# A change to a kernel

A Trainium2 kernel in Tile. Each change is traced through the code before it is run; then its result is given, and at the end why.

## The inputs

From the reference program:

~~~python
D_MODEL = 1024
BATCH = 1
SEQ = 512
DEPTH = 1
N_MEM = 256
D_FF = 2816
NORM_EPS = 1e-6
NEG_INF = -1e30
FORCE_SCORE = 1e4
NSA_HEADS = 8
NSA_GROUPS = 2
NSA_HPG = NSA_HEADS // NSA_GROUPS
NSA_HEAD_DIM = 64
CMP_BLOCK = 32
CMP_STRIDE = 16
CMP_HIDDEN = 256
SEL_BLOCK = 64
SEL_TOPK = 16
WINDOW = 512
WIN_QBLOCK = 128
SEL_QCHUNK = 16
REL_BUCKETS = 32
REL_MAX_DIST = 128
DN_HEADS = 4
DN_HEAD_DIM = 128
DN_CONV = 4
DN_CHUNK = 64
X_HEADS = 4
X_HEAD_DIM = 128
N_BRANCH = 3
NSA_Q = NSA_HEADS * NSA_HEAD_DIM
NSA_KV = NSA_GROUPS * NSA_HEAD_DIM
DN_W = DN_HEADS * DN_HEAD_DIM
X_W = X_HEADS * X_HEAD_DIM
IN_SPLITS = (NSA_Q, 6 * NSA_KV, 3 * NSA_HEADS, 3 * DN_W, DN_HEADS, DN_HEADS, DN_W, X_W)
IN_WIDTH = NSA_Q + 6 * NSA_KV + 3 * NSA_HEADS + 3 * DN_W + 2 * DN_HEADS + DN_W + X_W
kernel_name = "hybrid_nsa_deltanet_memory_macaron_block"
~~~

The reference program's inputs, by name, type and shape:

~~~text
x: float32 [1, 512, 1024]
mem: float32 [1, 256, 1024]
ffn1_pre_norm: float32 [1, 1024]
ffn1_w_gate: float32 [1, 1024, 2816]
ffn1_w_up: float32 [1, 1024, 2816]
ffn1_w_down: float32 [1, 2816, 1024]
ffn1_post_norm: float32 [1, 1024]
mix_pre_norm: float32 [1, 1024]
w_in: float32 [1, 1024, 3872]
cmp_pos_k: float32 [1, 32, 64]
cmp_pos_v: float32 [1, 32, 64]
cmp_k_w1: float32 [1, 2048, 256]
cmp_k_w2: float32 [1, 256, 64]
cmp_v_w1: float32 [1, 2048, 256]
cmp_v_w2: float32 [1, 256, 64]
rel_bias: float32 [32, 8]
dn_conv_w: float32 [1, 4, 1536]
dn_a_log: float32 [1, 4]
dn_dt_bias: float32 [1, 4]
dn_out_norm: float32 [1, 128]
mem_norm: float32 [1, 1024]
w_mem_kv: float32 [1, 1024, 1024]
w_branch_nsa: float32 [1, 512, 1024]
w_branch_dn: float32 [1, 512, 1024]
w_branch_mem: float32 [1, 512, 1024]
w_branch_gate: float32 [1, 1024, 3072]
w_out: float32 [1, 1024, 1024]
mix_post_norm: float32 [1, 1024]
ffn2_pre_norm: float32 [1, 1024]
ffn2_w_gate: float32 [1, 1024, 2816]
ffn2_w_up: float32 [1, 1024, 2816]
ffn2_w_down: float32 [1, 2816, 1024]
ffn2_post_norm: float32 [1, 1024]
~~~

## The kernel

This version passes the check below. Parts that the changes do not touch are left out, as marked.

~~~python
import contextlib
import math
import numpy as np
import concourse.bass as bass
import concourse.tile as tile
from concourse import mybir
from concourse._compat import with_exitstack
F32 = mybir.dt.float32
F32R = mybir.dt.float32r
BF16 = mybir.dt.bfloat16
I32 = mybir.dt.int32
AF = mybir.ActivationFunctionType
OP = mybir.AluOpType
AX = mybir.AxisListType
P = 128
D = 1024
KT = 8
TB = 4
SEQ = 512
NMEM = 256
DFF = 2816
FT = DFF // P
NH = 8
# ... lines 24 to 30 left out
PRM = {'order': ['i', 'a', 'w', 'c01', 'h01', 'c00', 'c10', 'c02', 'r0', 'h00', 'h02', 'c12', 'k0', 'h10', 'c22', 'l0', 'c11', 'h11', 'h12', 'r1', 'z', 'k1', 'c21', 'l1', 'h22', 'b0', 'c20', 'h21', 'e0', 'r2', 'h20', 'c32', 'd00', 'l2', 'c31', 'h31', 'k2', 'r3', 'c30', 'd01', 'l3', 'b1', 'd02', 'x0', 's00', 'e1', 'd10', 'h32', 'x1', 'd11', 'h30', 's01', 's02', 's03', 'q0', 'p0', 'o0', 'k3', 'p1', 'q3', 'p2', 'p3', 'd12', 's10', 'p4', 'q1', 'p5', 's11', 'p6', 'p7', 's12', 'q2', 'f', 's13', 'o1'], 'dma': {'l': 'sync', 'b': 'sync', 'd': 'scalar', 'c': 'sync', 'r': 'sync'}, 'off': {'h31': 400, 'h00': 20, 'r1': 50, 'h32': 50, 'h11': 200, 'h12': 200, 'd10': 100, 'A01': 100, 'A10': 100, 'A11': 100, 'A20': 100, 'A31': 100, 'A21': 200, 'x0': 20, 'x1': 20, 'C2': 50, 'L': 200, 'S310': 400, 'S001': 20, 'S311': 400, 'A30': 100, 'r0': 400, 'd02': 20, 's11': 50, 'V20': 400, 'l3': 100, 'q1': 20, 'f': 400, 'l1': 20, 'h20': 100, 'h22': 100, 'r3': 50, 'P010': 100, 'y': 100, 'h02': 50, 'S101': 20, 'A00': 100, 'Q0': 50, 'Q1': 50, 'Q2': 50, 'Q3': 50, 'P110': 400, 'V31': 50, 'd01': 200, 'o0': 400, 'p0': 50, 'p1': 50, 'p2': 50, 'p4': 50, 'p5': 50, 'p6': 50, 'p7': 50, 'b1': 20, 'h01': 100, 'M15': 20, 'P201': 400, 'e0': 100, 'e1': 100, 'o1': 20, 'q0': 50, 'q2': 20, 'h21': 20, 'd11': 50, 'p3': 50}, 'ph': 'e', 'po': 'ss', 'xpd': (0, 1, 2), 'order2': ['K1', 'K0', 'B', 'M10', 'C3', 'Q0', 'C0', 'Q1', 'S000', 'S001', 'P001', 'C1', 'P000', 'S010', 'C2', 'S011', 'V00', 'P010', 'S100', 'P011', 'S110', 'Q2', 'V01', 'P100', 'S101', 'W0', 'P101', 'S111', 'Q3', 'M12', 'V10', 'P110', 'S200', 'P111', 'S210', 'V11', 'P200', 'M14', 'S201', 'M15', 'P201', 'S211', 'W1', 'V20', 'P210', 'M11', 'P211', 'V21', 'S301', 'S300', 'W2', 'P301', 'S311', 'P300', 'L', 'M13', 'S310', 'G0', 'V30', 'P310', 'G2', 'M16', 'P311', 'V31', 'W3', 'A00', 'M00', 'M17', 'A01', 'G1', 'U0', 'A10', 'M05', 'A11', 'G3', 'A30', 'A31', 'U1', 'U3', 'M03', 'A20', 'A21', 'U2', 'M07', 'M22', 'M02', 'M20', 'M24', 'M06', 'M27', 'M21', 'M01', 'M26', 'M23', 'M04', 'M25'], 'order0': ['d0', 'p0', 'n0', 't0', 'd1', 'k2', 'k0', 'p2', 'p3', 'k1', 'n1', 'v', 'k3', 't1'], 'order3': ['s2', 's3', 's7', 's6', 's1', 's5', 's0', 's4', 'd01', 'd00', 'g', 'p0', 'd10', 'n0', 't0', 'd11', 'p1', 'n1', 't1'], 't3': (('mm', 'r'), ('e', 's')), 'pool': {'W2': 2, 's13': 3, 'k0': 0, 'k1': 0, 'k2': 0, 'k3': 2, 'p3': 1, 'C0': 0, 'C1': 0, 'C2': 0, 'C3': 2, 'S310': 0, 'L': 3, 'd11': 3, 'p0': 1, 'p1': 1, 'p2': 1, 'p4': 2, 'p5': 1, 'p6': 1, 'p7': 1, 'S311': 0, 'h01': 0, 'h00': 0, 'h02': 0, 'h10': 0, 'h11': 0, 'h12': 0, 'h22': 0, 'h21': 0, 'h20': 0, 'h31': 0, 'h30': 3, 'h32': 0, 'i': 2, 'P011': 2, 'c21': 0, 'd01': 2, 'S000': 0, 'S001': 0, 'S010': 0, 'S011': 0, 'S100': 0, 'S101': 0, 'S110': 0, 'S111': 0, 'S200': 0, 'S201': 0, 'S210': 0, 'S211': 0, 'S300': 0, 'S301': 0, 'M24': 2, 'G2': 2, 'A01': 0, 'M10': 2, 'M15': 2, 'M12': 2, 'M14': 2, 'M13': 2, 'M17': 2, 'M11': 2, 'M16': 2, 'M23': 0, 'M27': 3, 'M01': 2, 'M00': 2, 'M03': 0, 'M07': 2, 'M06': 0, 'M22': 2, 'M04': 2, 'M20': 2, 'M26': 3, 'M02': 0, 'M21': 2, 'M25': 2, 'M05': 2, 'c11': 1, 'o1': 3, 'P000': 2, 'P001': 1, 'P010': 2, 'P100': 2, 'P101': 2, 'P110': 2, 'P111': 2, 'P200': 2, 'P201': 2, 'P210': 2, 'P211': 2, 'P301': 0, 'P300': 2, 'P310': 2, 'P311': 2, 'c12': 0, 'b1': 1, 'x0': 0, 'x1': 0, 'V21': 0, 'c30': 0, 'c01': 0, 'c02': 0, 'c00': 0, 'c10': 0, 'c22': 0, 'c20': 0, 'c31': 0, 'c32': 0, 's01': 3, 'A31': 0, 'd12': 0, 'y': 2, 'G0': 2, 'G1': 2, 'G3': 2, 'U3': 0, 'W3': 2, 'r1': 2, 's12': 3, 'U2': 0, 'Q0': 2, 'Q1': 2, 'Q2': 2, 'Q3': 1, 's00': 3, 's02': 2, 's03': 3, 's10': 3, 's11': 3, 'e1': 2, 'd00': 1, 'U0': 0, 'U1': 0, 'l2': 0}, 'pool3': {'d00': 3, 'd01': 3, 'd10': 3, 'd11': 3, 'p1': 2, 't1': 3, 't0': 3, 's5': 2, 's7': 2, 's1': 2, 's0': 2, 's3': 2, 's6': 2, 's2': 2, 's4': 2, 'q0': 1}, 'pool0': {}, 'off0': {'p3': 20, 'n1': 50, 't1': 100}, 'off3': {'s1': 20, 's5': 200, 'g': 200, 't0': 400}, 'tt': ('e', 's'), 'order_s': ['t00', 'w10', 'w00', 't01', 't02', 'w01', 't03', 'w11', 'R0', 'F000', 'x', 't13', 'F101', 't10', 't11', 'F200', 't12', 'R1', 'c', 'F110', 'F211', 'F011'], 't0': ('e', 's'), 'rs': ((0, 1), (0, 0)), 'ra': (1, 1), 'warm': 8, 'pools': {'F000': 0, 'F101': 2, 'F200': 2, 'F011': 2, 'F110': 2, 'F211': 2, 'w10': 0, 'w11': 0, 't00': 0, 't01': 0, 't02': 0, 't03': 0, 't13': 0, 't10': 0, 't11': 0, 't12': 0, 'w00': 0, 'w01': 0}, 'ptc': 'vvs', 'cva': 'v', 'offs': {'t13': 100, 'R1': 400}, 'vnc': 's', 'sp3': 0, 'hsc': 'vv', 'sf2': 4, 'psc': 'vvvv', 'sp1': 0, 'vbs': 'v', 't1c': 'vs'}
class Body:
    def __init__(self, ctx, tc, a, out, tap):
        self.tc, self.nc, self.a, self.out, self.tap = tc, tc.nc, a, out, tap
        pool = lambda name, **k: ctx.enter_context(tc.tile_pool(name=name, **k))
        self.sp = pool("sp", bufs=2)
        self.cp = pool("cp", bufs=1)
        self.ring, self.ringi = None, 0
        self.nload, self.pool_every = 0, 0
        self.tp = pool("tp", bufs=2)
        self.wp = pool("wp", bufs=1)
        self.wx, self.nx = None, 0
# ... lines 43 to 45 left out
        wm = self.tp.tile([P, 512], BF16, tag="tmpb", bufs=2, name="wm")
# ... lines 47 to 50 left out
        pw = self.bank("o", "warm")
        for _ in range(PRM.get("warm", 10)):
            nc.tensor.matmul(pw, wm[:, :P], wm, start=True, stop=True)
        self.cst = self.cp.tile([P, C_END], F32, name="cst")
        nc.sync.dma_start(self.cst[:, :P], a["consts"][:, :P])
        x = self.load_x(a["x"], tbs=(0, 1))
        self.ident = self.cst[:, C_ID : C_ID + P]
        self.gpre = self.sp.tile([P, 4, KT], F32, name="gpre", bufs=1)
        self.msk = self.sp.tile([P, 9], F32, name="msk", bufs=1)
        nc.sync.dma_start(self.gpre, a["gains_pre"])
        self.x0 = x
        self.dmaq = 0
    def bank(self, tag, name):
        return self.ps.tile([P, 512], F32, tag=tag, bufs=self.BANKS[tag], name=name)
# ... lines 65 to 70 stand in the diff
    WB, WX = (4, 3, 3), (2, 2, 1)
    def wload(self, src, n=512, lo=None):
        nc = self.nc
        wp, (r, h, l) = self.wp, self.WB
        self.nx += 1
        if self.wx is not None and self.nx % 3 == 0:
            wp, (r, h, l) = self.wx, self.WX
        ring = self.ring if self.ring and self.ringi >= 0 else (None, None)
        new = lambda i, tag, dt, bufs: wp.tile([P, n], dt, tag=tag, name=tag, bufs=bufs) if ring[i] is None else ring[i][:, self.ringi % KT]
        raw, hi = new(0, "wraw", F32, r), new(1, "whi", F32R, h)
        if lo is None:
            lo = wp.tile([P, n], F32R, tag="wlo", name="wlo", bufs=l)
        self.ringi += 1
        nc.sync.dma_start(raw, src)
        nc.scalar.copy(hi, raw)
        self.nload += 1
        eng = nc.gpsimd if self.pool_every and self.nload % self.pool_every == 0 else nc.vector
        eng.tensor_tensor(lo, raw, hi.bitcast(F32), op=OP.subtract)
        return hi, lo
# ... lines 90 to 96 left out
    def split(self, hi, lo, src):
        self.nc.scalar.copy(hi, src)
        self.nc.vector.tensor_tensor(lo, src, hi.bitcast(F32), op=OP.subtract)
    def rsqrt(self, ss, n, scale, eps, name):
# ... lines 101 to 103 left out
        v.tensor_scalar(m, ss, float(scale), float(eps), op0=OP.mult, op1=OP.add)
# ... lines 105 to 114 left out
    def norm(self, xs, tbs, spread=False):
# ... lines 116 to 119 left out
            jk = self.tp.tile([P, D], BF16, tag="tmpa", bufs=2, name="junk")
# ... lines 121 to 128 left out
    def transp(self, xs, which, hi, lo, tbs, tags=("e",), ks=range(KT)):
# ... lines 130 to 140 left out
    def normT(self, xs, which, hi, lo, tbs, tags=("e",)):
        self.norm(xs, tbs)
        self.transp(xs, which, hi, lo, tbs, tags)
    def copy(self, eng, out, src):
        (self.nc.scalar.copy if eng == "s" else self.nc.vector.tensor_copy)(out, src)
    def scale(self, eng, out, src, r):
# ... lines 147 to 150 left out
    def rowscale(self, xs, tbs, RB, engs, tag, after=None):
# ... lines 152 to 155 left out
            jk = self.tp.tile([P, D], BF16, tag="tmpa", bufs=2, name="junk")
# ... lines 157 to 163 left out
        dg = self.tp.tile([P, n + 1, P], F32, tag="tmpb", bufs=2, name="dg")
# ... lines 165 to 173 left out
    def pn_tiles(self):
        return [self.cp.tile([P, 4, 512], F32, tag=t, name=t + "pn") for t in ("mth", "mtl")]
    def post_gain(self, gname, f, pool):
        gb = pool.tile([P, 2, 512], F32, tag="gb", name="gb", bufs=1)
        self.nc.sync.dma_start(gb.rearrange("p h d -> p (h d)"), self.a[gname].partition_broadcast(P))
        if f != 1.0:
            self.nc.vector.tensor_scalar(gb, gb, float(f), None, op0=OP.mult)
        return gb
    def postnorm(self, acc, x, gb, sc, tbs, store, tmp, pre=None, s2=None, last=False, spread=False, early=False):
        nc = self.nc
        n = len(tbs)
        pre = pre or {}
        if s2 is None:
            s2 = self.sp.tile([P, 2, n], F32, tag="s2", name="s2")
            self.sumsq(acc[0], s2, 0, n)
        else:
            s2 = s2[:, :, tbs[0] % s2.shape[2] :][:, :, :n]
        def gain(h):
            for i in range(n):
                if (h, i) not in pre:
                    t = pre[h, i] = tmp()
                    nc.vector.tensor_tensor(t, acc[h][i], gb[:, h], op=OP.mult)
        if last or early:
            gain(0)
        self.sumsq(acc[1], s2, 1, n)
# ... lines 199 to 201 left out
        nc.vector.tensor_tensor(ss, s2[:, 0], s2[:, 1], op=OP.add)
        if last:
            gain(1)
        r = self.rsqrt(ss, n, sc * sc / D, EPS, "rp")
# ... lines 206 to 209 left out
        for i, b in enumerate(tbs):
            for h in range(2):
                c = slice(h * 512, h * 512 + 512)
                if spread:
                    nc.scalar.activation(pre[h, i], pre[h, i], AF.Copy, scale=r[:, i : i + 1])
                    nc.gpsimd.tensor_tensor(x[b][:, c], x[b][:, c], pre[h, i], op=OP.add)
                else:
                    nc.vector.scalar_tensor_tensor(x[b][:, c], pre[h, i], r[:, i : i + 1], x[b][:, c], op0=OP.mult, op1=OP.add)
                if last:
# ... lines 219 to 246 stand in the diff
        n = 4 * len(ws)
        for k in range(n):
            wh, wl = ws[k // 4]
# ... lines 250 to 267 stand in the diff
            for k in range(kts - lag, kts):
                mm(i, k)
    def load_x(self, src, x=None, after=None, tbs=range(TB)):
        if x is None:
            ts = [self.tp.tile([P, 2, D], F32, tag=t, name=t, bufs=1) for t in ("xa", "xb")]
            x = [ts[b // 2][:, b % 2] for b in range(TB)]
        for b in tbs:
            i = self.nc.sync.dma_start(x[b], src[b * P : (b + 1) * P])
            if after is not None:
                self.order(i, after)
        return x
# ... lines 279 to 281 left out
    def xt(self):
        return (self.cp.tile([P, KT, SEQ], F32R, tag="xth", name="xth"),
                self.cp.tile([P, KT, SEQ], F32R, tag="xtl", name="xtl"))
    def mem_norm(self):
        mh = self.cp.tile([P, KT, NMEM], F32R, tag="mth", name="mth")
        ml = self.cp.tile([P, KT, NMEM], F32R, tag="mtl", name="mtl")
        xm = self.tp.tile([P, 2, D], F32, tag="xa", name="xm", bufs=1)
        self.nc.sync.dma_start(xm, self.a["mem"].rearrange("(b p) d -> p b d", p=P))
        self.normT([xm[:, 0], xm[:, 1]], 2, mh, ml, (0, 1))
        return mh, ml
    def mem_k(self, h, mh, ml, d):
        p = self.prod_fm(self.wload2(self.a["mem_k"][h]), mh, ml, slice(0, NMEM))
        self.mem_out(p, d[0][:, h * NMEM : (h + 1) * NMEM])
    def mem_out(self, p, d):
        t = self.tp.tile([P, 512], F32, tag="tmpb", name="mkv", bufs=2)[:, : p.shape[1]]
        self.nc.scalar.copy(t, p)
        self.nc.sync.dma_start(d, t)
    def mem_v(self, mh, ml, d):
        pv = [self.mm("pmv0"), self.mm("pmv1")]
        for k in range(KT):
            wh, wl = self.wload(self.a["mem_v"][0, k])
            for b in range(2):
                t = slice(b * P, b * P + P)
                self.mm3(pv[b], mh[:, k, t], ml[:, k, t], wh, wl, k == 0, k == KT - 1)
        for b in range(2):
            self.mem_out(pv[b], d[1][:, b * 512 : (b + 1) * 512])
    def tm_prod(self, wname, n, uh, ul):
        ps = [self.bank(t, "ptm") for t in ("mm", "mm", "o", "r")]
        for k in range(KT):
            wh, wl = self.wload(self.a[wname][k], n)
# ... lines 312 to 329 left out
    def dn_scalars(self, sm, mp):
# ... lines 331 to 334 left out
        sg = mp.tile([P, TB, 28], F32, name="sg28")
# ... lines 336 to 339 left out
        xa, na, mx, e, z, z2, pl = (t(s) for s in ("xa", "na", "mx", "spe", "spz", "spz2", "spp"))
# ... lines 341 to 357 left out
        gb = mp.tile([P, 32], F32, name="gbt")
        pg = self.bank("e", "pgc")
# ... lines 360 to 385 left out
    T4 = [P, TB, P]
# ... lines 387 to 389 left out
    def dn_head(self, h, s, y, sc, dp, d):
        nc, v, te = self.nc, self.nc.vector, self.nc.tensor
        beta = sc[2]
        T4, psb = self.T4, self.psb
# ... lines 394 to 417 left out
        T = (dp if s else self.da).tile(T4, F32, tag="qkT"[s::2], name="qkT"[s::2], bufs=4 if s else 1)
# ... lines 419 to 423 left out
    def dn_rows(self, h, sc, d):
        nc, g = self.nc, self.nc.gpsimd
        sg, gc, beta, nbg, dr = sc
# ... lines 427 to 435 left out
    def dn_lt(self, h, d, dp):
        nc, v, g, te = self.nc, self.nc.vector, self.nc.gpsimd, self.nc.tensor
# ... lines 438 to 461 left out
    def dn_subst(self, h, dp):
# ... lines 463 to 468 left out
        B = self.da.tile([NB, 2, 16, 16], F32, tag="Bi", name="Bi", bufs=1)
# ... lines 470 to 483 left out
    def dn_double(self, h, st, Dc, dp):
        nc, v, g, te = self.nc, self.nc.vector, self.nc.gpsimd, self.nc.tensor
        T4, psb = self.T4, self.psb
# ... lines 487 to 495 left out
    def dn_level(self, h, k, st, dp):
        nc, v, te = self.nc, self.nc.vector, self.nc.tensor
        T4, psb = self.T4, self.psb
# ... lines 499 to 504 left out
        for i in range(2):
            p = psb("s", "pt1")[:, :, :64]
            T1.append(dp.tile(T4, F32, tag="T1", name="T1", bufs=2))
# ... lines 508 to 531 left out
    def dn_states(self, h, n, st, nbg, dp, R):
        nc, v, te = self.nc, self.nc.vector, self.nc.tensor
# ... lines 534 to 536 left out
        ps, po, S = R["p"], R["o"], R["S"]
# ... lines 538 to 542 left out
        for i in range(2):
            te.matmul(ps[i][:, 1], st[h + i]["DT"][:, n], st[h + i]["vb"][:, n], start=True, stop=True)
            vns.append(dp.tile([P, P], F32, tag="vn", name="vn", bufs=4))
            (nc.scalar.copy if PRM.get("vnc", "s") == "s" else v.tensor_copy)(vns[i], ps[i][:, 1])
        S2 = [None, None]
        for i in range(2) if n < 3 else ():
            te.matmul(ps[i][:, 2], st[h + i]["kd"][:, n], vns[i], start=True, stop=True)
            S2[i] = dp.tile([P, P], F32, tag="S", name="S", bufs=4)
            if n:
                v.scalar_tensor_tensor(S2[i], S[i], st[h + i]["gl"][:, n : n + 1], ps[i][:, 2], op0=OP.mult, op1=OP.add)
            else:
                v.tensor_copy(S2[i], ps[i][:, 2])
        for i in range(2):
            if n:
                te.matmul(po[i][:, n], st[h + i]["qdT"][:, n], S[i], start=True, stop=False)
            te.matmul(po[i][:, n], st[h + i]["QK"][:, n], vns[i], start=not n, stop=True)
        R["S"] = S2
    def dn_out(self, h, po, zg, oh, ol, dp):
        nc, v, te = self.nc, self.nc.vector, self.nc.tensor
# ... lines 562 to 566 left out
        r = self.rsqrt(ss.rearrange("p i n -> p (i n)"), 2 * TB, 1.0 / P, EPS, "dor")
        for i in range(2):
            on = dp.tile(self.T4, F32, tag="on", name="on", bufs=2)
            pt = self.psb(("r", "o")[i], "pot")
            for n in range(TB):
                v.scalar_tensor_tensor(on[:, n], po[i][:, n], r[:, i * TB + n : i * TB + n + 1], zg[:, n, h + i], op0=OP.mult, op1=OP.mult)
                te.transpose(pt[:, n], on[:, n], self.ident)
            pt = pt.rearrange("p n d -> p (n d)")
# ... lines 575 to 586 stand in the diff
        n = self.RR // 16
        def part(i):
# ... lines 589 to 599 stand in the diff
            else:
                nc.sync.dma_start(dc[:, c], rp[::16])
        return dt, dc, part
    def tbl(self, dt, h, pool):
        t = pool.tile([P, SEQ], F32, tag="tbl", name="tbl", bufs=3)
        f = dt[h].rearrange("p x -> (p x)")
        n = self.RR
        for o in range(0, P, n):
            self.nc.sync.dma_start(t[o : o + n], bass.AP(tensor=f.tensor, offset=f.offset + 127 - o, ap=[[RL - 1, n], [1, SEQ]]))
        return t
    def cmp_bias(self, dc, src, op_):
        CB = op_.tile([P, TB, 4, 2, 32], F32, name="CB")
        for a in range(8):
            o = dc.offset + 7 - a
            self.nc.sync.dma_start(src[16 * a : 16 * a + 16], bass.AP(tensor=dc.tensor, offset=o, ap=[[NJ, 16], [16 * NJ, NH], [1, 56]]))
# ... lines 615 to 617 left out
    def cmp_in(self, which, uh, ul, cm):
# ... lines 619 to 621 left out
        X = cm.tile([P, 16, 2, 32], F32, name=f"X{which}")
        nc.gpsimd.memset(X, 0.0)
        p = self.prod_fm(self.wload2(self.a["w_cmp"][which]), uh, ul)
        for par in range(2):
            q = slice(64 * par, 64 * par + 64)
            for g in range(2):
                ev = p[64 * g : 64 * g + 64].rearrange("p (c m r) -> p m c r", m=8, r=2)
                for hf in range(2):
                    nc.vector.tensor_tensor(X[q, 8 * hf : 8 * hf + 8, g, :31], ev[:, :, hf : hf + 31, par],
                                            pos[q, 8 * hf : 8 * hf + 8, None].to_broadcast([64, 8, 31]), op=OP.add)
# ... lines 632 to 725 left out
    def nsa_soft(self, i, g, br, A, K, tb, sg, ap_):
        nc, v, te = self.nc, self.nc.vector, self.nc.tensor
# ... lines 728 to 746 left out
    def nsa_pt(self, Pm, ap_):
        nc, v, te = self.nc, self.nc.vector, self.nc.tensor
        PT = ap_.tile([P, 1280], F32, tag="PT", name="PT", bufs=2)
        for bank, kbs in enumerate(((0,), (1, 3), (2,))):
# ... lines 751 to 756 left out
            dst = PT[:, bank * 512 : bank * 512 + o]
            (nc.scalar.copy if PRM.get("ptc", "svs")[bank] == "s" else v.tensor_copy)(dst, pt[:, :o])
        return PT
    def nsa_pv(self, i, br, po, pts, vt):
        te = self.nc.tensor
# ... lines 762 to 767 left out
    def mem_soft(self, h, pr, mq, kT, PT, ap_):
        nc, v, te = self.nc, self.nc.vector, self.nc.tensor
# ... lines 770 to 784 left out
        pt = self.bank("s", "pmt")
        for kb in range(2):
            for q in range(2):
                te.transpose(pt[:, (2 * kb + q) * P : (2 * kb + q + 1) * P], Pm[:, q, kb * P : kb * P + P], self.ident)
        nc.scalar.copy(PT[:, :, pr * 256 : pr * 256 + 256], pt.rearrange("p (k q) -> p k q", k=2))
    def mem_pv(self, h, PT, vt, oh, ol):
        p = self.bank("r", "pmo")
        for kb in range(2):
            self.nc.tensor.matmul(p, vt[:, kb, h * P : h * P + P], PT[:, kb], start=kb == 0, stop=kb == 1)
        self.split(oh[:, h], ol[:, h], p)
    def merge_tile(self, br, j, uh, ul, oh, ol, mg, first):
        nc, v = self.nc, self.nc.vector
        pg = self.prod_fm(self.wload2(self.a["w_gate"][br * 8 + j]), uh, ul)
        t = self.tp.tile([P, SEQ], F32, tag="tmpa", bufs=2, name="tg")
        nc.scalar.activation(t, pg, AF.Tanh, scale=0.5)
        pp = self.prod_fm([self.wload(self.a["w_br"][br, j])], oh, ol)
        if first:
            return v.scalar_tensor_tensor(mg[:, j], t, 1.0, pp, op0=OP.add, op1=OP.mult)
        t2 = self.tp.tile([P, SEQ], F32, tag="tmpb", bufs=2, name="tg2")
        v.scalar_tensor_tensor(t2, t, 1.0, pp, op0=OP.add, op1=OP.mult)
        return nc.gpsimd.tensor_tensor(mg[:, j], mg[:, j], t2, op=OP.add)
    def tasks(self, task, order, pool0="", key=""):
        for t in order:
            off = PRM.get("off" + key, {}).get(t, 0)
            self.pool_every = PRM.get("pool" + key, {}).get(t, 2 if pool0 and t[0] not in pool0 else 0)
            with contextlib.ExitStack() as x:
                if off:
                    x.enter_context(self.tc.high_priority(offset=off))
                task[t[0]](*map(int, t[1:]))
    def run(self):
# ... lines 815 to 831 stand in the diff
            task = {
                "t": feat,
                "w": lambda i, c: pre[i].append(self.wload(a["ffn1_" + "gu"[i]][0][:, c * 512 : c * 512 + 512])),
                "x": lambda: self.load_x(a["x"], x, tbs=(2, 3)),
                "c": consts,
# ... lines 837 to 874 stand in the diff
        self.wx = None
        with tc.tile_pool(name="mx", bufs=1) as mp:
            big = self.tp.tile([P, 2 * D], F32, tag="xb", name="big", bufs=1)
            zg = self.tp.tile([P, TB, 4, P], F32, tag="xa", name="zg", bufs=1)
            odh = self.cp.tile([P, 4, SEQ], F32R, tag="mth", name="odh")
            odl = self.cp.tile([P, 4, SEQ], F32R, tag="mtl", name="odl")
            vt = big[:, :1024].rearrange("p (b c) -> p b c", b=TB)
            qT = [mp.tile([P, SEQ], F32, name=f"qT{i}") for i in range(4)]
            self.cw = mp.tile([P, 12, 4], F32, name="cw")
            self.dnog = mp.tile([P, 1], F32, name="dnog")
            def proj(dst, w, scale=1.0):
                p = self.prod_fm(self.wload2(w), uh, ul)
                nc.scalar.activation(dst, p, AF.Copy, scale=scale)
            with tc.tile_pool(name="cm", bufs=1) as cmp_, tc.tile_pool(name="da", bufs=1) as self.da, tc.tile_pool(name="dn", bufs=1) as dp:
                st, ys, Xs, R, E, sc = [{} for _ in range(4)], {}, {}, [{}, {}], {}, []
# ... lines 890 to 893 left out
                task = {
                    "i": lambda: E.update(sm=self.in_vs(uh, ul, mp, vt)),
                    "w": small,
                    "a": lambda: sc.extend(self.dn_scalars(E["sm"], mp)),
                    "z": lambda: self.in_z(uh, ul, zg),
                    "c": conv,
                    "h": lambda h, s: self.dn_head(h, s, ys[h, s], sc, dp, st[h]),
                    "r": lambda h: self.dn_rows(h, sc, st[h]),
                    "l": lambda h: self.dn_lt(h, st[h], dp),
                    "k": lambda h: self.dn_qk(h, st[h], dp),
                    "b": lambda i: R[i].update(Dc=self.dn_subst(2 * i, dp)),
                    "e": lambda i: self.dn_double(2 * i, st, R[i]["Dc"], dp),
                    "d": lambda i, k: self.dn_level(2 * i, k, st, dp),
# ... lines 907 to 915 left out
                sg = sc[0]
                self.tap("odh", odh)
            with tc.tile_pool(name="at", bufs=1) as ap_:
# ... lines 919 to 922 left out
                with tc.tile_pool(name="at2", bufs=1) as a2:
# ... lines 924 to 941 left out
                    def out(i):
                        q = slice(64 * (i % 2), 64 * (i % 2) + 64)
                        te = nc.tensor
                        te.matmul(E["po"], vbd[q], PTc[q, i // 2], start=False, stop=True, skip_group_check=True)
                        self.split(onh[:, i], onl[:, i], E["po"])
                    def mem_q(h):
                        E["G", h] = a2.tile([P, SEQ], F32, tag="mq", name="mq", bufs=2)
                        proj(E["G", h], a["w_mq"][h])
                    def mem_s(h, pr):
                        if pr == 0:
                            E["A", h] = a2.tile([P, 2, SEQ], F32, tag="PT", name="PTm", bufs=2)
                        self.mem_soft(h, pr, E["G", h], mkT, E["A", h], a2)
                    def mem_o(h):
                        if not om:
                            om.extend(self.cp.tile([P, 4, SEQ], F32R, tag=t, name="o" + t) for t in ("mth", "mtl"))
                        self.mem_pv(h, E["A", h], mvt, *om)
                    def merge(br, j):
                        src = ((onh, onl), (odh, odl), om)[br]
                        E["mark"] = self.merge_tile(br, j, uh, ul, *src, mg, j not in done)
                        done.add(j)
                    task = {
                        "K": lambda br: E.update({("K", br): self.k_stack(br, uh, ul, a2)}),
                        "M": merge, "B": bias_cmp, "L": load_mem,
                        "C": lambda qb: self.cmp_probs(qb, qT, kbd, E["CB"], sg, PTc, a2),
                        "Q": lambda i: E.update({("Q", i): self.q_stack(i, qT)}),
                        "S": soft, "V": pv, "W": out, "G": mem_q, "A": mem_s, "U": mem_o,
                        "P": lambda i, br, g: E.update({("P", i, br, g): self.nsa_pt(E.pop(("S", i, br, g)), a2)}),
                    }
                    self.pool_every = 2
                    self.tasks(task, PRM["order2"], "M")
                    mark = E["mark"]
                    self.pool_every = 0
                with tc.tile_pool(name="mo", bufs=1) as ap2:
                    self.tap("mg", mg)
                    mgh = ap2.tile([P, KT, SEQ], F32R, name="mgh")
                    mgl = ap2.tile([P, KT, SEQ], F32R, name="mgl")
                    x = self.load_x(dx1, after=mark)
# ... lines 979 to 986 stand in the diff
                        self.down_half(mgh, mgl, "w_out", KT, (2 * i, 2 * i + 1), accs[i][h], h)
                    def gain():
                        E["gb"] = self.post_gain("mix_post", 1.0, ap2)
                    def sums(i):
                        E["s", i] = self.sp.tile([P, 2, 2], F32, tag="s2", name="s2")
                        self.sumsq(accs[i][0], E["s", i], 0, 2)
                    def post(i):
                        t = (2 * i, 2 * i + 1)
                        self.postnorm(accs[i], x, E["gb"], 0.5, t, dx2, lambda: next(pres), E.get(("pre", i)), E.get(("s", i)))
                    task = {
                        "s": lambda j: self.split(mgh[:, j], mgl[:, j], mg[:, j]),
                        "d": down, "g": gain, "q": sums, "p": post,
                        "n": lambda i: self.rowscale(x, (2 * i, 2 * i + 1), RB, (PRM.get("sp3", 0) >> i & 1,) * 2, PRM["t3"][i][0]),
                        "t": lambda i: self.transp(x, 3, xh, xl, (2 * i, 2 * i + 1), PRM["t3"][i]),
                    }
# ... lines 1002 to 1022 stand in the diff
            (tbs, acc), (_, c) = parts
            self.postnorm(acc, x, gb, 1.0, tbs, self.out, tmp, last=True)
            for i in range(2):
                self.postnorm([c[0][i : i + 1], c[1][i : i + 1]], x, gb, 1.0, (2 + i,), self.out, tmp, last=True, spread=i == 0)
def host_layout(i):
    def wA(w):
        k, f = w.shape
# ... lines 1030 to 1035 left out
    a["mem"] = i["mem"][0]
    for n in (1, 2):
        a[f"ffn{n}_g"] = wA(i[f"ffn{n}_w_gate"][0])
        a[f"ffn{n}_u"] = wA(i[f"ffn{n}_w_up"][0])
        a[f"ffn{n}_d"] = wB(i[f"ffn{n}_w_down"][0])
        a[f"ffn{n}_post"] = i[f"ffn{n}_post_norm"][0]
    pre = [i["ffn1_pre_norm"][0], i["mix_pre_norm"][0], i["mem_norm"][0], i["ffn2_pre_norm"][0]]
    a["gains_pre"] = np.stack([g.reshape(KT, P).T for g in pre], axis=1)
# ... lines 1044 to 1049 left out
    a["w_vs"] = vs.reshape(KT, P, 288)
# ... lines 1051 to 1053 left out
    a["mem_k"] = wA(i["w_mem_kv"][0][:, :512])
# ... lines 1055 to 1088 left out
    a["masks"] = m
    return {k: np.ascontiguousarray(v) for k, v in a.items()}
@with_exitstack
def layer(ctx, tc, a, out, tap):
    Body(ctx, tc, a, out, tap).run()
TAPS = None
def kernel(**inputs):
    import concourse.bacc as bacc
# ... lines 1097 to 1103 stand in the diff
    out = nc.dram_tensor("out_0_dram", (SEQ, D), F32, kind="ExternalOutput").ap()
    def tap(name, t, shape=None):
        if TAPS is None or (TAPS and name not in TAPS):
            return
        o = nc.dram_tensor(f"tap_{name}", shape or t.shape, F32, kind="ExternalOutput").ap()
        nc.gpsimd.dma_start(o, t.bitcast(F32) if t.dtype != F32 else t)
    with tile.TileContext(nc) as tc:
        layer(tc, args, out, tap)
    r = run_bass_kernel_spmd(nc, [arrays], core_ids=[0])
    return r.results[0]["out_0_dram"].reshape(1, SEQ, D)
~~~

## The check

Each version is built for the chip and then run in the instruction-level simulator with its race detector on. The run must end, and the outputs must be finite and agree with the reference within bounds. A version can fail by a data race, a semaphore race, a deadlock, NaN or inf, wrong values, a read of memory that it has not written, or a refusal by the build. The simulator fills memory that was never written with NaN and refuses most reads of bytes that still belong to an earlier tile. Tile gives a tile its slot at its first write; tiles of one tag take their slots in the order in which the code first writes them, while other ready work may be reordered; a deadlock over slots is found when the kernel is built.

## Change 1, to the kernel above

~~~diff
--- before.py
+++ after.py
@@ -65,6 +65,8 @@
     BANKS = dict(mm=2, e=2, s=2, r=1, o=1)
     def mm(self, name="pmm"):
         return self.bank("mm", name)
+    def bank4(self, i):
+        return [self.bank(t, "acc_" + t) for t in (("mm", "mm", "o", "r"), ("e", "e", "s", "s"))[i]]
     def bank8(self):
         b = lambda t: self.bank(t, "acc_" + t)
         return [b("mm"), b("mm"), b("o"), b("r")], [b("e"), b("e"), b("s"), b("s")]
@@ -219,28 +221,128 @@
                     nc.sync.dma_start(store[b * P : (b + 1) * P, c], x[b][:, c])
             if not last:
                 nc.sync.dma_start(store[b * P : (b + 1) * P], x[b])
-    def ffn_up(self, n, xh, xl, RB, fp, split_f):
-        Hh = fp.tile([P, FT, SEQ], F32R, name="Hh")
-        Hl = fp.tile([P, FT, SEQ], F32R, name="Hl")
-        for t in (slice(0, 256), slice(256, 512)):
-            for f in range(split_f):
-                self.ffn_tile(n, f, t, xh, xl, RB, Hh, Hl, ("o", "r") if f % 2 else ("mm", "mm"))
-        for f in range(split_f, FT):
-            self.ffn_tile(n, f, slice(0, 512), xh, xl, RB, Hh, Hl)
-        return Hh, Hl
-    def ffn_tile(self, n, f, t, xh, xl, RB, Hh, Hl, tags=("mm", "mm"), pre=None):
+    def ffn_tile(self, n, f, t, xh, xl, RB, H, banks=None, tags=("mm", "mm"), pre=None):
         nc = self.nc
         w = t.stop - t.start
-        pg, pu = self.bank(tags[0], "pg")[:, :w], self.bank(tags[1], "pu")[:, :w]
+        pg, pu = banks or (self.bank(tags[0], "pg")[:, :w], self.bank(tags[1], "pu")[:, :w])
         for i, (p, nm) in enumerate(((pg, "g"), (pu, "u"))):
             self.prod_fm(pre[i] if pre else self.wload2(self.a[f"ffn{n}_{nm}"][f]), xh, xl, t, p)
         sg = self.tp.tile([P, SEQ], F32, tag="tmpa", bufs=2, name="sg")[:, :w]
         nc.vector.tensor_tensor(sg, pg, RB[:, t], op=OP.mult)
         nc.scalar.activation(sg, sg, AF.Silu)
         nc.gpsimd.tensor_tensor(sg, sg, RB[:, t], op=OP.mult)
-        hf = self.tp.tile([P, SEQ], F32, tag="tmpb", bufs=2, name="hf")[:, :w]
-        nc.vector.tensor_tensor(hf, sg, pu, op=OP.mult)
-        self.split(Hh[:, f, t], Hl[:, f, t], hf)
+        nc.vector.tensor_tensor(H[:, f, t], sg, pu, op=OP.mult)
+    OFFW = 48
+    T_B11, T_B21, T_B22, T_T1, T_T2, T_T3, T_T4 = range(7)
+    S_A11, S_A12, S_A22, S_S3, S_S1, S_S4, S_S2 = range(7)
+    def fast_set(self, tiles):
+        n, o = 7 * 512, self.OFFW
+        h, l = tiles if len(tiles) > 1 else (tiles[0], tiles[0][:, n:])
+        return [x[:, o : o + n].rearrange("p (q c) -> p q c", q=7) for x in (h, l)]
+    def fast_tokens(self, xh, xl, RB, hi, lo, room):
+        nc, v = self.nc, self.nc.vector
+        T4 = [P, 4, 256]
+        b11, b21, b22, t1, t2, t3, t4, b12 = f = [room[:, 2 * i : 2 * i + 2].rearrange("p a (b t) -> p (a b) t", t=256) for i in range(8)]
+        def quarter(dst, i, j, neg=False):
+            c = (slice(None), slice(4 * i, 4 * i + 4), slice(256 * j, 256 * j + 256))
+            nc.gpsimd.tensor_tensor(dst, xh[c].bitcast(F32), xl[c].bitcast(F32), op=OP.add)
+            rb = RB[:, None, 256 * j : 256 * j + 256].to_broadcast(T4)
+            if neg:
+                v.scalar_tensor_tensor(dst, dst, -1.0, rb, op0=OP.mult, op1=OP.mult)
+            else:
+                v.tensor_tensor(dst, dst, rb, op=OP.mult)
+        def split(i):
+            nc.scalar.copy(hi[:, i], f[i])
+            v.tensor_tensor(lo[i], f[i], hi[:, i].bitcast(F32), op=OP.subtract)
+        def one():
+            quarter(b12, 0, 1)
+            quarter(b11, 0, 0, True)
+            v.tensor_tensor(t1, b12, b11, op=OP.add)
+            quarter(b22, 1, 1)
+            v.tensor_tensor(t3, b12, b22, op=OP.subtract)
+            quarter(b21, 1, 0)
+        def two():
+            split(0)
+            v.tensor_tensor(t2, b22, t1, op=OP.subtract)
+            split(5)
+            v.tensor_tensor(t4, b21, t2, op=OP.subtract)
+            split(4)
+        def three():
+            for i in (1, 3, 6, 2):
+                split(i)
+        return [[(hi[:, i], lo[i]) for i in range(7)], one, two, three]
+    def fast_load(self, n, f, S, X):
+        nc, v = self.nc, self.nc.vector
+        hi, lo = S
+        q, s = X
+        g, u = self.a[f"ffn{n}_g"][f], self.a[f"ffn{n}_u"][f]
+        add = lambda *x: v.tensor_tensor(*x, op=OP.add)
+        nc.sync.dma_start(q[:, 0], g[:, :512])
+        nc.sync.dma_start(q[:, 3], u[:, :512])
+        nc.sync.dma_start(q[:, 2], u[:, 512:])
+        nc.sync.dma_start(q[:, 1], g[:, 512:])
+        for i in range(3):
+            nc.scalar.copy(hi[:, i], q[:, i])
+        add(s, q[:, 3:4].to_broadcast([P, 2, 512]), q[:, 0:3:2])
+        add(q[:, 3], s[:, 1], q[:, 0])
+        v.tensor_tensor(lo[:, :3], q[:, :3], hi[:, :3].bitcast(F32), op=OP.subtract)
+        add(q[:, 2], q[:, 3], q[:, 1])
+        for i, (x, c) in enumerate(((s, slice(3, 5)), (q[:, 2:], slice(5, 7)))):
+            for j in (1, 0) if i else (0, 1):
+                nc.scalar.copy(hi[:, c.start + j], x[:, j])
+            v.tensor_tensor(lo[:, c], x, hi[:, c].bitcast(F32), op=OP.subtract)
+    def fast_tile(self, f, S, T, banks, s7, H):
+        nc, v, te = self.nc, self.nc.vector, self.nc.tensor
+        hi, lo = S
+        a, q7, g, u = banks
+        a, q7, u = a[:, :256], q7[:, :256], u[:, :256]
+        def prod(out, w, t, start=False):
+            th, tl = T[t]
+            for k in range(4):
+                c = slice(k * P, k * P + P)
+                wh, wl = hi[:, w, c], lo[:, w, c]
+                m = lambda x, y, **kw: te.matmul(out, x, y, skip_group_check=True, **kw)
+                m(wh, th[:, k], start=start and k == 0, stop=False)
+                m(wl, th[:, k], start=False, stop=False)
+                m(wh, tl[:, k], start=False, stop=k == 3)
+        prod(a, self.S_A11, self.T_B11, True)
+        nc.scalar.activation(g[:, :256], a, AF.Copy, scale=-1.0)
+        prod(q7, self.S_S3, self.T_T3, True)
+        prod(a, self.S_S2, self.T_T2)
+        nc.scalar.copy(u, a)
+        prod(g[:, :256], self.S_A12, self.T_B21)
+        nc.scalar.copy(s7, q7)
+        prod(a, self.S_S1, self.T_T1)
+        nc.scalar.activation(g[:, 256:], a, AF.Copy, scale=-1.0)
+        prod(u, self.S_A22, self.T_T4)
+        up = self.tp.tile([P, SEQ], F32, tag="tmpb", bufs=2, name="up")
+        v.tensor_tensor(up[:, 256:], a, s7, op=OP.add)
+        v.tensor_tensor(up[:, :256], u, s7, op=OP.add)
+        prod(g[:, 256:], self.S_S4, self.T_B22)
+        sg = self.tp.tile([P, SEQ], F32, tag="tmpa", bufs=2, name="sg")
+        nc.scalar.activation(sg, g, AF.Silu)
+        v.tensor_tensor(H[:, f], sg, up, op=OP.mult)
+    def fast_phase(self, n, f0, xh, xl, RB, H, st):
+        sets = [self.fast_set([st.tile([P, 2 * 7 * 512 + 64], F32R, name="fset")])]
+        hi = st.tile([P, 7, 4, 256], F32R, name="thi")
+        quads = [st.tile([P, 4, 512], F32, name=f"fq{i}") for i in range(2)]
+        sums = st.tile([P, 2, 512], F32, name="fs")
+        s7 = [st.tile([P, 256], F32, name=f"s7{i}") for i in range(2)]
+        lo = [p.tile([P, 2, 4, 256], F32R, tag=t, name="t" + t, bufs=1) for p, t in ((self.tp, "xa"), (self.tp, "xb"), (self.cp, "mth"), (self.cp, "mtl"))]
+        T, *steps = self.fast_tokens(xh, xl, RB, hi, [lo[i // 2][:, i % 2] for i in range(7)], H[:, FT - 16 :])
+        steps[0]()
+        banks = [[self.bank(t, "s" + t) for t in ("mm", "r" if i else "o", "e", "s")] for i in range(2)]
+        for i in range(2):
+            self.ffn_tile(n, f0 + i, slice(0, SEQ), xh, xl, RB, H, banks[i][2:])
+            steps[1 + i]()
+        self.fast_load(n, f0 + 2, sets[0], (quads[0], sums))
+        sets.append(self.fast_set([self.cp.tile([P, KT * SEQ], F32R, tag=g, name="f" + g) for g in ("xth", "xtl")]))
+        self.fast_load(n, f0 + 3, sets[1], (quads[1], sums))
+        for f in range(f0 + 2, FT):
+            i = f % 2
+            self.fast_tile(f, sets[i], T, banks[i], s7[i], H)
+            if f + 2 < FT:
+                self.fast_load(n, f + 2, sets[i], (quads[i], sums))
     def prod_fm(self, ws, xh, xl, t=slice(0, 512), p=None):
         if p is None:
             p = self.mm("pfm")[:, : t.stop - t.start]
@@ -250,18 +352,19 @@
             c = slice((k % 4) * P, (k % 4) * P + P)
             self.mm3(p, wh[:, c], wl[:, c], xh[:, k, t], xl[:, k, t], k == 0, k == n - 1)
         return p
-    def down(self, Hh, Hl, wname, kts, tbs, acc):
-        for h in range(2):
-            self.down_half(Hh, Hl, wname, kts, tbs, acc[h], h)
-    def down_half(self, Hh, Hl, wname, kts, tbs, acc, h, lor=()):
+    def hsplit(self, H, Hh, Hl, k, t):
+        self.split(Hh[:, k], Hl[:, k], H[:, k, t])
+    def down_half(self, Hh, Hl, wname, kts, tbs, acc, h, lor=(), step=None, t0=0):
         lag = len(lor) and len(lor) + 1
         ws = {}
         def mm(i, k):
-            t = slice(tbs[i] * P, tbs[i] * P + P)
+            t = slice(tbs[i] * P - t0, tbs[i] * P - t0 + P)
             self.mm3(acc[i], Hh[:, k, t], Hl[:, k, t], *ws[k], k == 0, k == kts - 1)
         for k in range(kts):
             lo = lor[k - kts + lag - 1] if k > kts - lag else None
             ws[k] = self.wload(self.a[wname][h, k], lo=lo)
+            if step:
+                step(k)
             for i in range(1 if k >= kts - lag else len(tbs)):
                 mm(i, k)
         for i in range(1, len(tbs)):
@@ -575,12 +678,12 @@
             nc.scalar.activation(oh[:, h + i], pt, AF.Copy, scale=self.dnog)
             v.scalar_tensor_tensor(ol[:, h + i], pt, self.dnog, oh[:, h + i].bitcast(F32), op0=OP.mult, op1=OP.subtract)
     RR = 64
-    def bias_table(self, fp):
+    def bias_table(self, room):
         nc = self.nc
         rb = self.sp.tile([33, NH], F32, name="rb", bufs=1)
         nc.gpsimd.memset(rb[32:33], NEG)
         nc.sync.dma_start(rb[:32], self.a["rel_bias"])
-        rw = fp.tile([33, NH, 16], F32, name="rw")
+        rw = room[:33, 8, :128].rearrange("p (h r) -> p h r", h=NH)
         nc.gpsimd.tensor_copy(rw, rb[:, :, None].to_broadcast([33, NH, 16]))
         dt = self.dr.tile([NH, self.RR, RL], F32, name="dtb")
         dc = self.dr.tile([NH, 16 * NJ], F32, name="dtc")
@@ -589,11 +692,11 @@
             o, w = ((0, RL), (RL, 16 * NJ))[i // 2]
             w = w // 2
             c = slice(i % 2 * w, i % 2 * w + w)
-            oneh = fp.tile([33, w], F32, tag="oneh", name="oneh", bufs=2)
+            oneh = room[:33, 2 * i, :w]
             nc.sync.dma_start(oneh, self.a["onehot"][:, o + c.start : o + c.stop])
-            p = self.bank("e", "prb")[:, :w]
+            p = self.bank("or"[i % 2], "prb")[:, :w]
             nc.tensor.matmul(p, rw.rearrange("p h r -> p (h r)"), oneh, start=True, stop=True)
-            rp = fp.tile([P, w], F32, tag="rp", name="rp", bufs=2)
+            rp = room[:, 2 * i + 1, :w]
             nc.vector.tensor_copy(rp, p)
             if i < 2:
                 nc.sync.dma_start(dt[:, :, c].rearrange("h (r q) x -> (h r) q x", q=n), rp[:, None, :].to_broadcast([P, n, w]))
@@ -815,17 +918,17 @@
         nc, tc, a = self.nc, self.tc, self.a
         dx1 = self.dr.tile([SEQ, D], F32, name="dx1")
         dx2 = self.dr.tile([SEQ, D], F32, name="dx2")
-        with tc.tile_pool(name="wx1", bufs=1) as self.wx, tc.tile_pool(name="f1", bufs=1) as fp:
+        with tc.tile_pool(name="f1", bufs=1) as fp, contextlib.ExitStack() as x1:
             x = self.x0
             xh, xl = self.xt()
-            RB = fp.tile([P, SEQ], F32, tag="gb", name="RB", bufs=1)
-            H = [fp.tile([P, FT, SEQ], F32R, name="H" + c) for c in "hl"]
+            RB = self.cp.tile([P, SEQ], F32, name="RB")
+            H = fp.tile([P, FT, SEQ], F32, name="H")
             pre, last = {0: [], 1: []}, {}
             def feat(i, k):
                 last[i] = self.transp(x, 0, xh, xl, (2 * i, 2 * i + 1), PRM["t0"], (2 * k, 2 * k + 1))
             def tile(f, i, tags):
                 t = slice(256 * i, 256 * i + 256) if i < 2 else slice(0, 512)
-                self.ffn_tile(1, f, t, xh, xl, RB, *H, (("mm", "mm"), ("o", "r"))[tags], None if f or i else pre)
+                self.ffn_tile(1, f, t, xh, xl, RB, H, None, (("mm", "mm"), ("o", "r"))[tags], None if f or i else pre)
             def consts():
                 nc.sync.dma_start(self.cst[:, P:], a["consts"][:, P:])
                 nc.sync.dma_start(self.msk, a["masks"])
@@ -837,38 +940,51 @@
                 "R": lambda i: self.rowscale(x, (2 * i, 2 * i + 1), RB, PRM["rs"][i], "es"[i], PRM["ra"][i] and last.get(i)),
                 "F": tile,
             }
-            self.tasks(task, PRM["order_s"], key="s")
-            self.pool_every = 0
-            for f in range(int(max(t[1] for t in PRM["order_s"] if t[0] == "F")) + 1, FT):
-                tile(f, 2, 0)
-                if f == 6:
-                    dt, dc, part = self.bias_table(fp)
-                    part(0)
-                elif f in (10, 14, 18):
-                    part(f // 4 - 1)
-            mh, ml = self.mem_norm()
-            b4, c4 = self.bank8()
-            acc = [[b4[:2], b4[2:]], [c4[:2], c4[2:]]]
-            lor = [fp.tile([P, 512], F32R, tag=t, name="lor", bufs=2) for t in ("oneh", "oneh", "rp")]
+            with tc.tile_pool(name="wx0", bufs=1) as self.wx:
+                self.tasks(task, PRM["order_s"], key="s")
+                self.pool_every = 0
+                f0 = int(max(t[1] for t in PRM["order_s"] if t[0] == "F")) + 1
+                dt, dc, part = self.bias_table(H[:, 6:])
+                for i in range(4):
+                    part(i)
+                while f0 % 2:
+                    tile(f0, 2, 0)
+                    f0 += 1
+            self.wx = None
+            with tc.tile_pool(name="st1", bufs=1) as st:
+                self.fast_phase(1, f0, xh, xl, RB, H, st)
+            dw = x1.enter_context(tc.tile_pool(name="dw1", bufs=1))
+            self.wx = x1.enter_context(tc.tile_pool(name="wx1", bufs=1))
+            Hh, Hl = (dw.tile([P, FT, 256], F32R, name="H" + c) for c in "hl")
+            mem, acc = [], []
+            lor = [dw.tile([P, 512], F32R, tag="lor", name="lor", bufs=3) for _ in range(3)]
             tmp = lambda: self.tp.tile([P, 512], F32, tag="tmpb", bufs=2, name="pn")
             dmkv = self.dr.tile([2, P, 1024], F32, name="dmkv")
-            x = self.load_x(a["x"])
             uh, ul = self.xt()
-            gb = self.post_gain("ffn1_post", 0.5, fp)
+            gb = self.post_gain("ffn1_post", 0.5, dw)
             def post(b):
                 i = b // 2
                 tbs = (b,) if i else (0, 1)
                 self.postnorm([h[b % 2 : b % 2 + len(tbs)] for h in acc[i]], x, gb, 1.0, tbs, dx1, tmp, early=i)
             def down(i):
+                def step(k):
+                    self.hsplit(H, Hh, Hl, k, slice(256 * i, 256 * i + 256))
+                    if k == 4 and not i:
+                        mem.extend(self.mem_norm())
                 for h in range(2):
-                    self.down_half(*H, "ffn1_d", FT, (2 * i, 2 * i + 1), acc[i][h], h, lor if i and h else ())
+                    if not h:
+                        b4 = self.bank4(i)
+                        acc.append([b4[:2], b4[2:]])
+                    self.down_half(Hh, Hl, "ffn1_d", FT, (2 * i, 2 * i + 1), acc[i][h], h, lor if i and h else (), None if h else step, 256 * i)
+                if not i:
+                    self.load_x(a["x"], x)
             task = {
                 "d": down,
                 "p": post,
                 "n": lambda i: self.norm(x, (2 * i, 2 * i + 1), bool(PRM.get("sp1", 0) >> i & 1)),
                 "t": lambda i: self.transp(x, 1, uh, ul, (2 * i, 2 * i + 1), (("mm", "r"), ("e", "s"))[i]),
-                "k": lambda h: self.mem_k(h, mh, ml, dmkv),
-                "v": lambda: self.mem_v(mh, ml, dmkv),
+                "k": lambda h: self.mem_k(h, *mem, dmkv),
+                "v": lambda: self.mem_v(*mem, dmkv),
             }
             self.tasks(task, PRM["order0"], key="0")
             self.pool_every = 0
@@ -979,8 +1095,7 @@
                     self.ring = (ap2.tile([P, KT, SEQ], F32, name="woraw"), None)
                     b4, c4 = self.bank8()
                     accs = [[b4[:2], b4[2:]], [c4[:2], c4[2:]]]
-                    *pres, RB = [t[:, i] for t in self.pn_tiles() for i in range(4)]
-                    pres = iter(pres + pres[:1])
+                    pres = iter([t[:, i] for t in self.pn_tiles() for i in range(4)])
                     xh, xl = self.xt()
                     E = {}
                     def down(i, h):
@@ -1002,21 +1117,34 @@
                     self.tasks(task, PRM["order3"], key="3")
                     self.ring = None
                     self.pool_every = 0
-        with tc.tile_pool(name="wx2", bufs=1) as self.wx, tc.tile_pool(name="f2", bufs=1) as fp:
-            H = self.ffn_up(2, xh, xl, RB, fp, PRM.get("sf2", 3))
+        with tc.tile_pool(name="f2", bufs=1) as fp, contextlib.ExitStack() as x1:
+            H = fp.tile([P, FT, SEQ], F32, name="H")
+            n = PRM["sf2"]
+            with tc.tile_pool(name="wx2", bufs=1) as self.wx:
+                for t in (slice(0, 256), slice(256, 512)):
+                    for f in range(n):
+                        self.ffn_tile(2, f, t, xh, xl, RB, H, None, ("o", "r") if f % 2 else ("mm", "mm"))
+            self.wx = None
+            with tc.tile_pool(name="st2", bufs=1) as st:
+                self.fast_phase(2, n, xh, xl, RB, H, st)
+            dw = x1.enter_context(tc.tile_pool(name="dw2", bufs=1))
+            self.wx = x1.enter_context(tc.tile_pool(name="wx3", bufs=1))
+            Hh, Hl = (dw.tile([P, FT, 256], F32R, name="H" + c) for c in "hl")
             x = self.load_x(dx2)
             b4, c4 = self.bank8()
             self.ring = (self.cp.tile([P, KT, SEQ], F32, tag="xth", name="ringr"), self.cp.tile([P, KT, SEQ], F32R, tag="xtl", name="ringh"))
             self.ringi = -6
             parts = (((0, 1), [b4[:2], b4[2:]]), ((2, 3), [c4[:2], c4[2:]]))
-            lor = fp.tile([P, 3, 512], F32R, name="lor")
+            lor = dw.tile([P, 3, 512], F32R, name="lor")
             lor = [lor[:, i] for i in range(3)]
             lo4 = self.cp.tile([P, 4, 512], F32R, tag="mtl", name="lo4")
             lor += [lo4[:, i] for i in range(4)]
             for tbs, acc in parts:
                 for h in range(2):
-                    self.down_half(*H, "ffn2_d", FT, tbs, acc[h], h, lor if h and tbs[0] else ())
-            gb = self.post_gain("ffn2_post", 0.5, fp)
+                    t0 = tbs[0] * P
+                    step = (lambda k: self.hsplit(H, Hh, Hl, k, slice(t0, t0 + 256))) if h == 0 else None
+                    self.down_half(Hh, Hl, "ffn2_d", FT, tbs, acc[h], h, lor if h and t0 else (), step, t0)
+            gb = self.post_gain("ffn2_post", 0.5, dw)
             pre = self.cp.tile([P, 4, 512], F32, tag="mth", name="pre")
             pre = iter([pre[:, i % 4] for i in range(8)])
             tmp = lambda: next(pre)
@@ -1097,7 +1225,7 @@
     from concourse.bass_utils import run_bass_kernel_spmd
     inputs = {k: np.asarray(v) for k, v in inputs.items()}
     arrays, args = {}, {}
-    nc = bacc.Bacc("TRN2", target_bir_lowering=False, num_devices=1)
+    nc = bacc.Bacc("TRN2", target_bir_lowering=False, num_devices=1, dynamic_dma_scratch_size=2048)
     for name, v in host_layout(inputs).items():
         arrays[f"in_{name}_dram"] = v
         args[name] = nc.dram_tensor(f"in_{name}_dram", v.shape, mybir.dt.from_np(v.dtype), kind="ExternalInput").ap()
~~~

### Trace

1. Hunks in order.
- `bank4`: four PSUM banks of tags mm, mm, o, r or e, e, s, s.
- `ffn_up` removed; `ffn_tile` writes one fp32 `H[:, f, t]`. New `fast_set`, `fast_tokens`, `fast_load`, `fast_tile`, `fast_phase`: a seven-product block scheme using tags xa, xb, mth, mtl, xth, xtl, scratch `H[:, FT-16:]` and eight banks.
- `hsplit`; `down_half` gains `step` and `t0`.
- `bias_table`: `rw`, `oneh`, `rp` become views of H; bank tag "o" or "r".
- FFN1: RB moves to cp; pools wx0, st1, dw1, wx1; `mem_norm` moves into `step`; x is reloaded into the old tiles.
- Mixer: `pres` has eight views and RB is reused.
- FFN2: the same scheme with pools wx2, st2, dw2, wx3.
- DMA scratch becomes 2048 bytes.

2. Is the algebra right? `q0=g[:, :512]=A11`, `q1=A12`, `q2=u[:, 512:]=A22`, `q3=u[:, :512]=A21`.
- `s0=A21+A11`, which is S3. `s1=A21+A22`, which is S1. `q3=s1+A11` is S2. `q2=S2+A12` is S4, written after `lo[:, :3]` has read A22.
- Slots 3, 4, 5, 6 hold S3, S1, S4, S2, matching the constants.
- `b11=-B11`, `t1=B12-B11`, `t3=B12-B22`, `t2=B22-B12+B11`, `t4=B21-t2`.
- Starting from `a=-A11B11`, `g0=A11B11+A12B21` is C11.
- `a+S2T2` is copied to u. In `u+A22T4+S3T3`, the A11 terms are -B11 + (B22-B12+B11) + (B12-B22) = 0. The A21 terms give B11 and the A22 terms give B21, which is C21.
- The third value of `a` has A11 terms B22-B12, A21 terms B22, A22 terms B22. Adding s7 gives A21B12+A22B22, which is C22. The negation plus S4·B22 gives A11B12+A12B22, which is C12.

The arithmetic holds. RB is already inside the tokens, so Silu needs no further scale.

3. Do the ScalarE seeds survive? `prod(g[:, :256], ...)`, `prod(u, ...)` and `prod(g[:, 256:], ...)` use `start=False` on data that ScalarE wrote. The Trainium skill, "PSUM — Partial Sum Buffer", states that ScalarE writes leave the written-bits alone. A matmul without first_mm therefore adds only where a bit is set, and the page warns that a nonzero seed is unsafe otherwise.
- `g, u = banks[i][2:]`, tags e and s, are first written by `ffn_tile(..., slice(0, SEQ), ..., banks[i][2:])`. That is a full 128×512 group, and it sets every bit.
- In `fast_tile`, `start=True` goes only to `a` (mm) and `q7` (o or r), which are separate tiles in separate banks.
- The eight banks take mm 2, o 1, r 1, e 2, s 2, exactly `BANKS`. All stay live to the last trip.

The bits stay set and the seeds are added to. The mid-group reads of `a` are ordinary dependencies on a tracked tile.

4. Loop indices.
- FFN1: the highest F index is 2, so f0=3. `tile(3, 2, 0)` makes f0=4, and the plain tiles are 4 and 5. Columns 0–2 get both halves from F000/F011, F101/F110, F200/F211.
- The fast trips run f=6 (set 0), f=7 (set 1), f=13 (set 1, loads 15), f=19 (loads 21), and f=20, 21 with no load.
- FFN2: n=4 gives the same parity.
- `fset` holds 7232 floats. The lo view spans 3584+48 to 7216, and the hi view ends at 3632. Set 1 ends at 3632 of 4096.

All of these are in range.

5. The scratch in H. `room=H[:, 6:]` holds eight pairs, rows 6..21. Every `f[i]` is written in `one` or `two` before its split: t2 and t4 in `two`, with `split(6)` in `three`. The plain tiles write rows 4 and 5, outside the room. `H[:, 6]` is overwritten after the splits in code order, on one tracked tile.

`bias_table` uses rows 6..14 (`oneh` at 0, 2, 4, 6; `rp` at 1, 3, 5, 7; `rw` at 8) before `one`, each written before it is read. The values RL and NJ are left out. The unchanged `bank(...)[:, :w]` already bounds w by 512.

6. Tags xa and xb in FFN1. This is the new danger. `x = self.x0` comes from `load_x`, which makes `ts` with tags xa and xb, `bufs=1`. The old line `x = self.load_x(a["x"])` made fresh tiles after the up phase. It is removed, and the new line is `self.load_x(a["x"], x)` at the end of `down(0)`. With `x` given, `if x is None` is skipped, so the DMA writes the original tiles. They are then read by `postnorm`, `norm` and `transp` (tasks p0, n0, t0, through t1).

A tile is released after all its accessors, so the original xa and xb tiles now live to the end of FFN1's down phase. Between their first use and that reload:
- `fast_phase` makes `lo` tiles on `(self.tp, "xa")` and `(self.tp, "xb")` with `bufs=1`. `split(0)` writes `lo[0][:, 0]`, on tag xa.
- `step(4)` calls `mem_norm`, whose `xm` has `tag="xa", bufs=1`.

Can "txa" get a slot? The only slot of tag xa is held by the original tile. Its release waits on `postnorm`, which reads `acc`. `acc` comes from `down_half`, which reads Hh, split from `H[:, 6..21]`. Those rows come from `fast_tile`, whose `m(wh, tl[:, k])` for T_B11 reads `lo[0]`, and that needs the slot. The same cycle holds for xb: `split(2)` and `split(3)` write `lo[1]`, and p2 and p3 read `x[2]` and `x[3]`. These are data dependencies, so no reordering breaks them. This is a cycle over slots, found at build.

7. The other tags.
- xth and xtl: set 1 follows the last reads of xh and xl (`one` and the two plain tiles). `uh, ul` are first written in t0, after the last fast tile.
- mth and mtl: the token lo tiles end with the fast phase, before `mem_norm`.
- FFN2: the old x is last read in the mixer's transposes, and `x = self.load_x(dx2)` makes fresh tiles after `fast_phase`, so there is no cycle.
- `pres`: two postnorms take 2×2 each, 8 in all, matching eight views.
- The e and s tiles of `bank4(1)` are first written in d1, after `mem_norm` has used e.

8. Space in KiB per partition, in the fast phase. st takes 28.25+28+16+4+2 = 78.25 and H takes 44. wp takes 20. tp takes at least 16+8+4 = 28. cp takes 32+16+2 = 50, plus cst. That is about 220.25 plus cst and sp.

The Trainium skill, "SBUF — State Buffer", gives 224 KiB, so 222 remain after the 2 KiB scratch. In bytes this is 225536 of about 227,200, with tmpa counted at [P, D] bf16 = 2048 bytes ×2. Correcting tp: tmpa is 4096 and tmpb is 4096, so tp = 24576 and the total is 221440, leaving about 5,700 for cst and sp. `C_END` is left out, so the total cannot be closed.

9. Engine legality. GpSimd operands are all SBUF. Each VectorE add in `fast_tile` reads one PSUM input (`a` or `u`) with `s7` in SBUF. ScalarE's PSUM writes are fp32. F32R tiles are written by ScalarE and VectorE only, and the DMAs land in F32 `quads`.

10. Weighing. The algebra, the bit state and the indices close. The space margin is thin and undetermined, so a refusal for space is possible. The slot cycle of step 6 is certain on every schedule: the original x tiles are kept alive across later `bufs=1` tiles of the same tags that they depend on. The forecast is a deadlock found at build.

Verdict before the run: it deadlocks (chance of passing: 5 in 100).

### Result

The version deadlocked.

~~~text
DeadlockException: Deadlock detected!
Tile txa_827 (needed by I-927, InstTensorTensor from kernel.py::256) is waiting for a slot of tag 'xa' of pool 'tp' (bufs=1); all of that tag's slots are held by xa_88.
Tile txb_828 (needed by I-1014, InstTensorTensor from kernel.py::256) is waiting for a slot of tag 'xb' of pool 'tp' (bufs=1); all of that tag's slots are held by xb_89.
Tile whi_2876 (needed by I-2879, InstTensorCopy from kernel.py::87) is waiting for a slot of tag 'whi' (without tag= or offset=, a tile's tag is its name) of pool 'wp' (bufs=3); all of that tag's slots are held by whi_2820, whi_2834, whi_2862.
Tile wraw_3024 (needed by I-3027, InstDMACopy from kernel.py::86) is waiting for a slot of tag 'wraw' (without tag= or offset=, a tile's tag is its name) of pool 'wp' (bufs=4); all of that tag's slots are held by wraw_2875, wraw_2968, wraw_2982, wraw_3010.
If the tiles on a line above must be live at the same time, raise bufs= for their tag or give some of them another tag.
  line 1238, in kernel: with tile.TileContext(nc) as tc:
~~~

## Trying a fix

Step 6 found it: xa_88 and xb_89 are the original x tiles, kept alive by the reload, while txa_827 and txb_828 are the token tiles waiting behind them. The whi_2876 and wraw_3024 lines are down-phase loads stalled downstream. The reload needs fresh tiles.

~~~diff
--- before.py
+++ after.py
@@ -978,5 +978,5 @@
                     self.down_half(Hh, Hl, "ffn1_d", FT, (2 * i, 2 * i + 1), acc[i][h], h, lor if i and h else (), None if h else step, 256 * i)
                 if not i:
-                    self.load_x(a["x"], x)
+                    x[:] = self.load_x(a["x"])
             task = {
                 "d": down,
~~~

The original tiles now end with the first normalisation. Tag xa passes from x to the token tile, then xm, then the fresh x; xb skips xm. The slice assignment updates the list that postnorm, norm and transp read, so no closure keeps old views. No bytes are added. The space margin, resting on C_END, and numerical bounds hidden by the deadlock remain the risk. Chance of passing: 83 in 100.

The patched version passed the check.

The pass confirms that fresh tiles break both cycles and that no second fault stood behind them in the check; the patched version was not run on a chip. The patch cures the fault and adds no order beyond slot reuse. It gives up only the reload into the old tiles. The same assignment could also stand right after `mem.extend(self.mem_norm())`, where `xm` is already written; that was not run.

## Why change 1 failed

The deciding rule is the builder's. The check's description states that a slot is given at a tile's first write, and the message shows the later tile of a `bufs=1` tag waiting while the earlier one holds the only slot, which it keeps until its last access. Before the change, `x = self.load_x(a["x"])` made fresh tiles after `mem_norm`, so the first x had no reader in the down phase.

On a chip. The build stops while the instructions are being ordered, so no program exists and nothing reaches a chip.

The trace in hindsight. Step 6 decided it and named both blocked tags.

Step 8's first count is false: "tp takes at least 16+8+4 = 28" should be 16+4+4 = 24 KiB, which makes "225536" into 221440. The step corrected this itself. Its open total rested on the left-out `C_END`; step 5 rested on RL and NJ. The patched version builds with the same pools, so the space doubt is settled for the check.

Step 9's "F32R tiles are written by ScalarE and VectorE only" is too wide: `wload` writes its F32R `lo` on `nc.gpsimd` when `pool_every` selects it. That had no part in the deadlock.

Steps 2 to 4 on the algebra, the PSUM seeds and the indices hold in the simulator, since the patched version passed with those lines as the change wrote them.

To carry over. When a change lengthens a tile's life, for instance by reloading into it instead of making a new one, list the later tiles of its tag that must wait for its slot; with `bufs=1` these are all that the code first writes before its last access. Then check whether that last access depends on any of them.
